# A change to a kernel

A Trainium2 kernel in Tile for eight cores. Each change is traced through the code before it is run; then its result is given, and at the end why.

## The inputs

From the reference program:

~~~python
D_MODEL = 1024
BATCH = 1
SEQ = 1024
DEPTH = 1
D_MIX = D_MODEL
SB_HEADS = 8
HEAD_DIM = 64
SB_WIDTH = SB_HEADS * HEAD_DIM
CONV_GROUPS = 8
CONV_WIDTH = D_MIX - SB_WIDTH
CONV_K = 3
SB_BLOCK = 128
N_KEYS = 128
N_EXPERTS = N_KEYS * N_KEYS
PEER_HEADS = 8
PEER_DK = 256
D_HALF = PEER_DK // 2
PEER_TOPK = 16
PEER_CHUNK = 128
EPS = 1e-6
kernel_name = "hymba_sb_conv_peer_block"
_drawn_inputs = setup_float32
def setup_float32(seed: int = 0) -> dict:
    key = jax.random.key(0)
    ks = jax.random.split(key, 14)
    f32 = jnp.float32
    nrm = lambda k, shape, s: jax.random.normal(k, shape, f32) * s
    gain = lambda k, shape: 1.0 + 0.02 * jax.random.normal(k, shape, f32)
    return {
        "x": jax.random.normal(ks[0], (BATCH, SEQ, D_MODEL), f32),
        "mix_norm_g": gain(ks[1], (DEPTH, D_MODEL)),
        "w_in": nrm(ks[2], (DEPTH, D_MODEL, 3 * SB_WIDTH + 3 * CONV_WIDTH), D_MODEL ** -0.5),
        "conv_w": nrm(ks[3], (DEPTH, CONV_K, CONV_WIDTH), 0.5),
        "conv_b": nrm(ks[4], (DEPTH, CONV_WIDTH), 0.02),
        "attn_out_g": gain(ks[5], (DEPTH, SB_WIDTH)),
        "conv_out_g": gain(ks[6], (DEPTH, CONV_WIDTH)),
        "w_out": nrm(ks[7], (DEPTH, D_MIX, D_MODEL), D_MIX ** -0.5),
        "ffn_norm_g": gain(ks[8], (DEPTH, D_MODEL)),
        "peer_wq": nrm(ks[9], (DEPTH, D_MODEL, PEER_HEADS * PEER_DK), D_MODEL ** -0.5),
        "peer_keys": nrm(ks[10], (DEPTH, 2, PEER_HEADS, N_KEYS, D_HALF), D_HALF ** -0.5),
        "peer_u": nrm(ks[11], (DEPTH, N_EXPERTS, D_MODEL), D_MODEL ** -0.5),
        "peer_v": nrm(ks[12], (DEPTH, N_EXPERTS, D_MODEL), 0.5),
        "final_norm_g": gain(ks[13], (D_MODEL,)),
    }
def setup_float32(seed=0):
    import zlib
    import numpy as np
    out = dict(_drawn_inputs(seed))
    spreads = {}
    factors = {}
    for name, (base, spread) in spreads.items():
        noise = np.random.default_rng([zlib.crc32(name.encode()), seed]).standard_normal(out[name].shape)
        drawn = base * np.exp(spread * noise) if base else spread * noise
        out[name] = __import__('jax').numpy.asarray(drawn.astype(out[name].dtype))
    for name, factor in factors.items():
        out[name] = (out[name] * factor).astype(out[name].dtype)
    return out
def setup_inputs():
    return {k: jnp.asarray(v).astype(jnp.bfloat16) for k, v in setup_float32(0).items()}
~~~

## The kernel

This version passes the check below.

~~~python
import concourse.bass as bass
from concourse import mybir
from concourse.kernels.custom_comms.mesh import tile_mesh_reducescatter_device
ACT = mybir.ActivationFunctionType
OP = mybir.AluOpType
BF = mybir.dt.bfloat16
F32 = mybir.dt.float32
I32 = mybir.dt.int32
AX = mybir.AxisListType
GROUPS = [list(range(8))]
def input_shard_spec():
    return {
        "peer_u": (None, ("core_a", "core_b", "hbm"), None),
        "peer_v": (None, ("core_a", "core_b", "hbm"), None),
    }
def kernel(tc, ins, outs):
    nc = tc.nc
    x_d = ins["x"][0]
    w_in_d = ins["w_in"][0]
    w_out_d = ins["w_out"][0]
    wq_d = ins["peer_wq"][0]
    keys_d = ins["peer_keys"][0]
    u_d = ins["peer_u"][0]
    v_d = ins["peer_v"][0]
    out_d = outs[0][0]
    pid = nc.sync.partition_id()
    def exchange(out_ap, in_ap, stream=None, **pat):
        with tc.collective(replica_groups=GROUPS, shared_outs=[out_ap], sems=1, stream=stream) as cc:
            (recv,) = cc.sems
            inc = cc.remote_dma_broadcast_einops(out_ap, in_ap, remote_sem=recv, **pat)
            cc.wait_inc(recv, inc, acquire=[out_ap])
    pers_cm = tc.sbuf_pool(name="pers", bufs=1)
    pers = pers_cm.__enter__()
    ps_cm = tc.psum_pool(name="psum", bufs=1)
    ps = ps_cm.__enter__()
    def mm_tile(shape=(128, 512), dt=F32):
        return ps.tile(list(shape), dt, name="mm", tag="mm", bufs=3)
    def ut_tile(shape=(128, 8, 128), dt=BF):
        return ps.tile(list(shape), dt, name="ut", tag="ut", bufs=2)
    def av_tile(shape=(128, 512), dt=F32):
        return ps.tile(list(shape), dt, name="av", tag="av", bufs=1)
    def w_tile(shape=(128, 512), dt=F32):
        return ps.tile(list(shape), dt, name="wps", tag="wps", bufs=2)
    def after(inst, target):
        tc.add_manual_dep(inst.ins, target.ins.name, mybir.DependencyInfo(mybir.DependencyClass.Sync, mybir.DependencyReason.DATA), reason="order")
    ut_cm = tc.sbuf_pool(name="utp", bufs=1, side="right")
    utp = ut_cm.__enter__()
    wsrc = pers.tile([128, 512], BF, name="wsrc")
    nc.vector.memset(wsrc[:], 0.0)
    negones = pers.tile([128, 128], BF, name="negones")
    nc.vector.memset(negones[:], -1.0)
    df = pers.tile([128, 128], F32, name="df")
    di = ii = pers.tile([128, 128], I32, name="ii")
    nc.gpsimd.iota(di[:], [[1, 128]], base=0, channel_multiplier=-1)
    nc.vector.tensor_copy(df[:], di[:])
    ident = pers.tile([128, 128], BF, name="ident")
    nc.vector.tensor_single_scalar(ident[:], df[:], 0.0, op=OP.is_equal)
    mhalf = pers.tile([128, 1], F32, name="mhalf")
    nc.vector.memset(mhalf[:], -0.5)
    nc.gpsimd.iota(ii[:], [[1, 128]], base=0, channel_multiplier=0)
    cmask = pers.tile([128, 128], BF, name="cmask")
    negL = pers.tile([128, 128], BF, name="negL")
    half2 = pers.tile([128, 2], BF, name="half2")
    pair = pers.tile([128, 128], F32, name="pair")
    identf = pers.tile([128, 128], F32, name="identf")
    iot = pers.tile([128, 128, 16], BF, name="iot")
    def consts_attention():
        nc.vector.tensor_single_scalar(cmask[:], df[:], 0.0, op=OP.is_gt)
        nc.vector.tensor_scalar(negL[:], df[:], 0.0, -1.0, op0=OP.is_le, op1=OP.mult)
        nc.vector.memset(half2[:], 0.0)
        nc.vector.memset(half2[0:64, 0:1], 1.0)
        nc.vector.memset(half2[64:128, 1:2], 1.0)
    def consts_iot(tmp):
        iob = tmp.tile([128, 128], BF, name="iob")
        nc.vector.tensor_copy(iob[:], ii[:])
        nc.vector.tensor_copy(iot[:], iob[:].unsqueeze(2).to_broadcast([128, 128, 16]))
    def consts_sel(tmp):
        nc.vector.memset(eps[:], 1e-6)
        pai = tmp.tile([128, 64], I32, name="pai")
        nc.gpsimd.iota(pai[:], [[0, 64]], base=0, channel_multiplier=1)
        nc.vector.tensor_scalar(pai[:], pai[:], 15, 2, op0=OP.bitwise_and, op1=OP.logical_shift_left)
        paf = tmp.tile([128, 64], F32, name="paf")
        iaf = tmp.tile([128, 64], F32, name="iaf")
        nc.vector.tensor_copy(paf[:], pai[:])
        nc.vector.tensor_copy(iaf[:], ii[:, 0:64])
        nc.vector.tensor_tensor(out=paf[:], in0=iaf[:], in1=paf[:], op=OP.subtract)
        for dq in range(4):
            nc.vector.tensor_single_scalar(sel[:, dq, :], paf[:], float(dq), op=OP.is_equal)
    def consts_pair(tmp):
        pmi = tmp.tile([64, 64], I32, name="pmi")
        nc.gpsimd.iota(pmi[:], [[0, 64]], base=0, channel_multiplier=1)
        nc.vector.tensor_single_scalar(pmi[:], pmi[:], 2, op=OP.logical_shift_right)
        pmf = tmp.tile([64, 64], F32, name="pmf")
        nc.vector.tensor_copy(pmf[:], pmi[:])
        iof = tmp.tile([64, 64], F32, name="iof")
        nc.vector.tensor_single_scalar(pmi[:], ii[0:64, 0:64], 2, op=OP.logical_shift_right)
        nc.vector.tensor_copy(iof[:], pmi[:])
        nc.vector.tensor_tensor(out=pair4[:], in0=iof[:], in1=pmf[:], op=OP.is_equal)
    def spread_gain_a(tmp):
        s4i = tmp.tile([4, 64], I32, name="s4i")
        nc.vector.tensor_single_scalar(s4i[:], ii[0:4, 0:64], 3, op=OP.bitwise_and)
        s4f = tmp.tile([4, 64], F32, name="s4f")
        nc.vector.tensor_copy(s4f[:], s4i[:])
        sel4 = tmp.tile([4, 64], BF, name="sel4")
        nc.vector.tensor_scalar(sel4[:], s4f[:], df[0:4, 0:1], 0.0, op0=OP.add, op1=OP.is_equal)
        return sel4
    def spread_gain_b(sel4):
        fgp = w_tile([64, 256])
        nc.tensor.matmul(fgp[:], lhsT=sel4[:], rhs=fraw[:], start=True, stop=True)
        nc.vector.tensor_copy(fg[:], fgp[:])
    UT = utp.tile([128, 16, 8, 128], BF, name="UT")
    xn_all = [utp.tile([128, 8, 8, 64], BF, name=f"xn_all{h}") for h in range(2)]
    xnT = [pers.tile([128, 8, 64], BF, name=f"xnT{h}") for h in range(2)]
    x1 = [pers.tile([128, 512], F32, name=f"x1_{h}") for h in range(2)]
    keysT = pers.tile([128, 16, 128], BF, name="keysT")
    fg = pers.tile([64, 256], BF, name="fg")
    sel = pers.tile([128, 4, 64], BF, name="sel")
    pair4 = pers.tile([64, 64], F32, name="pair4")
    eps = pers.tile([64, 1], F32, name="eps")
    dr_cm = tc.tile_pool(name="dram", bufs=1, space=bass.MemoryType.DRAM)
    dr = dr_cm.__enter__()
    x1d = [dr.tile([64, 1024], F32, name=f"x1d{h}") for h in range(2)]
    gT = pers.tile([128, 24], F32, name="gT")
    cT = pers.tile([128, 4], F32, name="cT")
    def rstd(ms, scale, rows):
        t = pers.tile([128, ms.shape[1]], F32, name="rs_t", tag="rs_t", bufs=4)
        r = pers.tile([128, ms.shape[1]], F32, name="rs_r", tag="rs_r", bufs=4)
        nc.vector.tensor_scalar(t[:rows], ms, scale, 1e-6, op0=OP.mult, op1=OP.add)
        nc.gpsimd.tensor_tensor(out=r[:rows], in0=t[:rows], in1=mhalf[:rows].to_broadcast([rows, ms.shape[1]]), op=OP.pow)
        return r
    mid_cm = tc.sbuf_pool(name="mid", bufs=1)
    mid = mid_cm.__enter__()
    wq = [mid.tile([128, 4, 2048], BF, name=f"wq{k}", offset=16384 * k) for k in range(2)]
    wout = mid.tile([128, 8, 1024], BF, name="wout", offset=32768)
    us_cm = tc.sbuf_pool(name="ustp", bufs=1, side="right", reuse_waits="tile")
    us = us_cm.__enter__()
    fc_cm = tc.sbuf_pool(name="frontC", bufs=1)
    fc = fc_cm.__enter__()
    fa_cm = tc.sbuf_pool(name="frontA", bufs=1)
    fa = fa_cm.__enter__()
    graw = fc.tile([24, 128], BF, name="graw")
    nc.scalar.dma_start(out=graw[0:8, :], in_=ins["mix_norm_g"][0].rearrange("(r f) -> r f", r=8))
    nc.scalar.dma_start(out=graw[8:16, :], in_=ins["ffn_norm_g"][0].rearrange("(r f) -> r f", r=8))
    nc.scalar.dma_start(out=graw[16:24, 0:64], in_=ins["attn_out_g"][0].rearrange("(r f) -> r f", r=8))
    nc.scalar.dma_start(out=graw[16:24, 64:128], in_=ins["conv_out_g"][0].rearrange("(r f) -> r f", r=8))
    fraw = fc.tile([4, 256], BF, name="fraw")
    nc.scalar.dma_start(out=fraw[:], in_=ins["final_norm_g"].rearrange("(q c) -> q c", q=4))
    craw = fc.tile([4, 128], BF, name="craw")
    nc.gpsimd.memset(craw[:], 0.0)
    xt = []
    def load_x(n):
        t = mid.tile([128, 1024], BF, name=f"xt{n}", offset=2048 * n)
        nc.sync.dma_start(out=t[:], in_=x_d[n * 128:(n + 1) * 128, :])
        xt.append(t)
    wS = fa.tile([128, 8, 3, 2, 64], BF, name="wS")
    w_in_v = w_in_d.rearrange("(c p) (s f) -> p c s f", p=128, s=6)
    def load_w(s):
        nc.sync.dma_start(out=wS[:, :, s % 3, s // 3, :], in_=w_in_v[:, :, s, bass.ds(pid * 64, 64)])
    load_x(0)
    load_x(1)
    load_w(0)
    load_w(3)
    load_x(2)
    load_x(3)
    load_w(1)
    load_w(4)
    x_own = [fc.tile([128, 512], BF, name=f"xown{h}") for h in range(2)]
    def load_own(h):
        for dh in range(2):
            nc.sync.dma_start(out=x_own[h][64 * dh:64 * dh + 64, :], in_=x_d[bass.ds(pid * 64 + 512 * h, 64), dh * 512:(dh + 1) * 512])
    load_own(1)
    load_w(2)
    load_w(5)
    nc.sync.dma_start(out=craw[0:3, 64:128], in_=ins["conv_w"][0][:, bass.ds(pid * 64, 64)])
    nc.sync.dma_start(out=craw[3:4, 64:128], in_=ins["conv_b"][:, bass.ds(pid * 64, 64)])
    selr = fa.tile([8, 4, 128], BF, name="selr")
    u_v = u_d.rearrange("(j e) d -> j e d", e=128)
    ust = []
    def load_u(j):
        t = us.tile([128, 1024], BF, name="ust", tag="ust", bufs=12)
        d = nc.sync.dma_start(out=t[:], in_=u_v[j])
        after(d, own["sent"] if j < 2 else own["qz"] if j < 3 else sqi[0])
        ust.append(t)
    load_own(0)
    def load_wout(r0, target=None):
        for part in range(2):
            d = nc.sync.dma_start(out=wout[64 * part:64 * part + 64, r0:r0 + 4], in_=w_out_d[512 * part + 64 * r0:512 * part + 64 * r0 + 256, :].rearrange("(r p) d -> p r d", p=64))
            if target:
                after(d, target)
    load_wout(0)
    kraw = us.tile([128, 2, 128], BF, name="kraw")
    wq_v = wq_d.rearrange("(c p) n -> p c n", p=128)
    def load_wq(c, target):
        after(nc.sync.dma_start(out=wq[c // 4][:, c % 4, :], in_=wq_v[:, c, :]), target)
    def load_rest():
        for two in range(2):
            after(nc.sync.dma_start(out=kraw[:, two, :], in_=keys_d[two][bass.ds(pid, 1)].rearrange("h n d -> n (h d)")), sqi[0])
        for j in range(3, 16):
            load_u(j)
    def ut_group(j, eng="v"):
        tp = ut_tile()
        for c in range(8):
            nc.tensor.transpose(tp[:, c, :], ust[j][:, c * 128:(c + 1) * 128], ident[:])
        if eng == "a":
            return nc.scalar.copy(UT[:, j], tp[:])
        return nc.vector.tensor_copy(UT[:, j], tp[:])
    def keys_group():
        tp = ut_tile([128, 2, 128])
        for k in range(2):
            nc.tensor.transpose(tp[:, k, :], kraw[:, k, :], ident[:])
        kpay = us.tile([128, 2, 128], BF, name="kpay")
        nc.vector.tensor_copy(kpay[:], tp[:])
        exchange(keysT[:].rearrange("p (r t) n -> p r t n", t=2), kpay[:], "out", repeat="R p t n -> S p R t n")
    ms_cm = tc.manual_schedule(engines={mybir.EngineType.PE, mybir.EngineType.DVE, mybir.EngineType.Activation})
    ms_cm.__enter__()
    def warm(n):
        wt = av_tile()
        for k in range(n):
            nc.tensor.matmul(wt[:], lhsT=negones[:], rhs=wsrc[:], start=True, stop=True)
    def gains():
        gps = ut_tile([128, 24])
        nc.tensor.transpose(gps[:], graw[:], ident[0:24, 0:24])
        nc.vector.tensor_copy(gT[:], gps[:])
    def conv_gains():
        gps = ut_tile([128, 4])
        nc.tensor.transpose(gps[:], craw[:], ident[0:4, 0:4])
        nc.vector.tensor_copy(cT[:], gps[:])
    g_mix, g_ffn, g_out = gT[:, 0:8], gT[:, 8:16], gT[:, 16:24]
    def table(func):
        d = pers.tile([128, 1], F32, name="tbl", tag="tbl", bufs=2)
        nc.scalar.activation(d[:], mhalf[:], func)
    def scale_w(g, cs=range(8)):
        for c in cs:
            w = wS[:, c, g]
            if c >= 5:
                nc.scalar.activation(w, w, ACT.Copy, scale=g_mix[:, c:c + 1])
            else:
                nc.vector.tensor_scalar(w, w, g_mix[:, c:c + 1], None, op0=OP.mult)
    xT = mid.tile([128, 8, 512], BF, name="xT", offset=16384)
    xa = mid.tile([128, 8, 8, 64], BF, name="xa", offset=24576)
    pj = [fc.tile([128, 1024], BF, name=f"pj{g}") for g in range(3)]
    ssq = [fa.tile([128, 4], F32, name="ss0")]
    rb = [fa.tile([128, 512], F32, name="rb0")]
    def xtr(n, eng="v"):
        tp = ut_tile()
        for c in range(8):
            nc.tensor.transpose(tp[:, c, :], xt[n][:, c * 128:(c + 1) * 128], ident[:])
        (nc.scalar.copy if eng == "a" else nc.vector.tensor_copy)(xT[:, :, n * 128:(n + 1) * 128], tp[:])
    def sqx(n, eng="a"):
        if eng == "p":
            junkp = fa.tile([128, 1024], BF, name="junkp", tag="junkp", bufs=1)
            nc.gpsimd.tensor_tensor_reduce(out=junkp[:], in0=xt[n][:], in1=xt[n][:], scale=1.0, scalar=0.0, op0=OP.mult, op1=OP.add, accum_out=ssq[n // 4][:, n % 4:n % 4 + 1])
            return
        acc = ssq[n // 4][:, n % 4:n % 4 + 1]
        if eng == "a":
            junk = fa.tile([128, 1024], BF, name="junk", tag="junk", bufs=1)
            nc.scalar.activation(junk[:], xt[n][:], ACT.Square, accum_out=acc)
        else:
            junkv = fa.tile([128, 1024], BF, name="junkv", tag="junkv", bufs=1)
            nc.vector.tensor_tensor_reduce(out=junkv[:], in0=xt[n][:], in1=xt[n][:], scale=1.0, scalar=0.0, op0=OP.mult, op1=OP.add, accum_out=acc)
    own = {}
    def own_a():
        junko = fa.tile([128, 512], BF, name="junko")
        own["ss"] = fa.tile([128, 1], F32, name="sso")
        nc.scalar.activation(junko[:], x_own[1][:], ACT.Square, accum_out=own["ss"][:])
    def own_b():
        spo = ut_tile([128, 1], F32)
        nc.tensor.matmul(spo[:], lhsT=pair[:], rhs=own["ss"][:], start=True, stop=True)
        ro = rstd(spo[:], 1.0 / 1024, 128)
        scale_w(2, (0, 1, 2))
        own["xs"] = fa.tile([128, 512], BF, name="xs")
        nc.vector.tensor_scalar(own["xs"][:], x_own[1][:], ro[:, 0:1], None, op0=OP.mult)
    def own_c():
        tp = ut_tile([128, 4, 128])
        for k in range(4):
            nc.tensor.transpose(tp[:, k, :], own["xs"][:, k * 128:(k + 1) * 128], ident[:])
        pay = fa.tile([128, 8, 64], BF, name="pay")
        own["sent"] = nc.scalar.copy(pay[:].rearrange("p (dh k) t -> p k dh t", dh=2), tp[:].rearrange("p k (dh t) -> p k dh t", dh=2))
        exchange(xa[:], pay[:], repeat="R p c t -> S p R c t")
        load_u(0)
        load_wout(4, own["sent"])
        load_u(1)
    rrow = {}
    def rows_a(th):
        rrow[th] = rstd(ssq[th][:], 1.0 / 1024, 128)
    def rows_a2(th):
        r = rrow[th]
        rhl = fa.tile([128, 8], BF, name="rhl", tag="rhl", bufs=2)
        nc.vector.tensor_copy(rhl[:, 0:4], r[:])
        nc.vector.tensor_tensor(out=rhl[:, 4:8], in0=r[:], in1=rhl[:, 0:4], op=OP.subtract)
        rrow[th] = rhl
    def rows_b(th):
        rhl = rrow[th]
        rTp = ut_tile([8, 128])
        nc.tensor.transpose(rTp[:], rhl[:], ident[:])
        rTs = fa.tile([8, 128], BF, name="rTs", tag="rTs", bufs=2)
        nc.vector.tensor_copy(rTs[:], rTp[:])
        rrow[th] = rTs
    def rows_c(th):
        rbp = w_tile()
        for k in range(4):
            nc.tensor.matmul(rbp[:, k * 128:(k + 1) * 128], lhsT=selr[:, k, :], rhs=rrow[th][:], start=True, stop=True)
        nc.scalar.copy(rb[th][:], rbp[:])
    pps = {}
    def proj_mm(th, g, hooks={}, cs=range(8), cols=None, order=None):
        if (th, g) not in pps:
            pps[th, g] = av_tile() if (th, g) == (0, 2) else mm_tile()
        p = pps[th, g]
        cols = cols or slice(0, 512)
        first, last = (order or range(8))[0], (order or range(8))[7]
        for c in (order or cs):
            if c in hooks:
                hooks[c](th)
            nc.tensor.matmul(p[:, cols], lhsT=wS[:, c, g].rearrange("p a b -> p (a b)"), rhs=xa[:, :, c, :] if th else xT[:, c, cols], start=(c == first), stop=(c == last))
    def proj_ev(th, g, part=None, half=None):
        lo, hi_ = (0, 512) if half is None else (256 * half, 256 * half + 256)
        sl = slice(th * 512 + lo, th * 512 + hi_)
        p = pps[th, g][:, lo:hi_]
        if th:
            if part == "q":
                own["qz"] = nc.vector.tensor_single_scalar(qz[0:64, sl], p[0:64], 0.125, op=OP.mult)
            elif part == "g":
                nc.vector.tensor_copy(pj[0][64:128, sl], p[64:128])
            else:
                nc.scalar.copy(pj[g][:, sl], p)
            return
        r = rb[0][:, lo:hi_]
        if part == "q":
            nc.vector.scalar_tensor_tensor(qz[0:64, sl], p[0:64], 0.125, r[0:64], op0=OP.mult, op1=OP.mult)
        elif part == "g":
            nc.vector.tensor_tensor(out=pj[0][64:128, sl], in0=p[64:128], in1=r[64:128], op=OP.mult)
        else:
            nc.vector.tensor_tensor(out=pj[g][:, sl], in0=p, in1=r, op=OP.mult)
    qz = fc.tile([128, 1024], BF, name="qz")
    nc.gpsimd.memset(qz[64:128, :], 0.0)
    vt = fc.tile([128, 8, 2, 64], BF, name="vt")
    def vtr(th):
        vps = w_tile([128, 4, 64], BF) if th else ut_tile([128, 4, 64])
        for k in range(4):
            n = 4 * th + k
            nc.tensor.transpose(vps[:, k, :], pj[2][0:64, n * 128:(n + 1) * 128], ident[0:64, 0:64])
        (nc.scalar.copy if th else nc.vector.tensor_copy)(vt[:, 4 * th:4 * th + 4], vps[:].unsqueeze(2).to_broadcast([128, 4, 2, 64]))
    consts_attention()
    nc.vector.tensor_single_scalar(identf[:], df[:], 0.0, op=OP.is_equal)
    nc.vector.tensor_copy(pair[:], identf[:])
    for po in (0, 64):
        nc.vector.tensor_copy(pair[po:po + 64, 64 - po:128 - po], identf[po:po + 64, po:po + 64])
    seltmp = fa.tile([8, 4], F32, name="seltmp")
    nc.vector.tensor_tensor(out=seltmp[:], in0=identf[0:8, 0:4], in1=identf[0:8, 4:8], op=OP.add)
    nc.vector.tensor_copy(selr[:], seltmp[:].unsqueeze(2).to_broadcast([8, 4, 128]))
    warm(8)
    xtr(0)
    sqx(0)
    xtr(1)
    sqx(1)
    gains()
    scale_w(0)
    sqx(2)
    xtr(2)
    sqx(3, "a")
    xtr(3)
    mix = [0, 5, 1, 6, 2, 7, 3, 4]
    proj_mm(0, 0, cols=slice(0, 256), order=mix)
    rows_a(0)
    scale_w(1, (5, 6, 7, 0, 1, 2, 3, 4))
    rows_a2(0)
    fb_cm = tc.sbuf_pool(name="frontB", bufs=1)
    fb = fb_cm.__enter__()
    send = fb.tile([128, 1024], BF, name="send")
    hi = slice(64, 128)
    u = fb.tile([128, 1026], BF, name="u")
    nc.vector.memset(u[hi, 0:2], 0.0)
    dg = fb.tile([128, 3, 128], BF, name="dg")
    def conv_taps():
        conv_gains()
        for k in range(3):
            nc.gpsimd.tensor_scalar(dg[hi, k, :], ident[hi, :], cT[hi, k:k + 1], None, op0=OP.mult)
    def conv_u(h):
        a, b = 512 * h, 512 * h + 512
        return (nc.gpsimd if h else nc.vector).tensor_tensor(out=u[hi, a + 2:b + 2], in0=pj[1][hi, a:b], in1=pj[2][hi, a:b], op=OP.mult)
    def conv_y(h):
        a, b = 512 * h, 512 * h + 512
        yp = w_tile()
        for k in range(3):
            nc.tensor.matmul(yp[:], lhsT=dg[hi, k, :], rhs=u[hi, a + k:b + k], start=(k == 0), stop=(k == 2))
        nc.vector.scalar_tensor_tensor(send[hi, a:b], yp[hi], cT[hi, 3:4], pj[0][hi, a:b], op0=OP.add, op1=OP.mult)
    conv_t = {}
    def conv_tap(out, k, bias):
        nc.scalar.activation(out, u[hi, 512 + k:1024 + k], ACT.Identity, scale=cT[hi, k:k + 1], bias=bias)
    def conv_a():
        y = rb[0][hi]
        t = conv_t["t"] = fa.tile([128, 1024], BF, name="junk", tag="junk", bufs=1)[:].bitcast(F32)[hi]
        conv_tap(y, 0, cT[hi, 3:4])
        conv_tap(t, 1, 0.0)
        nc.gpsimd.tensor_tensor(out=y, in0=y, in1=t, op=OP.add)
    def conv_b():
        y, t = rb[0][hi], conv_t["t"]
        conv_tap(t, 2, 0.0)
        nc.gpsimd.tensor_tensor(out=y, in0=y, in1=t, op=OP.add)
        nc.gpsimd.tensor_tensor(out=send[hi, 512:1024], in0=y, in1=pj[0][hi, 512:1024], op=OP.mult)
    kT = pj[1]
    sp, S = {}, {}
    k2 = fb.tile([128, 4, 128], BF, name="k2")
    def k2_copy(th):
        nc.sync.dma_start(out=k2[hi, 2 * th:2 * th + 2, :], in_=pj[1][0:64].rearrange("p (j two n) -> p j two n", two=2, n=128)[:, 2 * th:2 * th + 2, 1, :])
    def q2_copy():
        nc.sync.dma_start(out=qz[hi, 512:1024], in_=qz[0:64, 512:1024])
    def scores_mm(out, h, j, c0, **kw):
        cols = slice(512 * h + c0, 512 * h + 512)
        if h == 0:
            nc.tensor.matmul(out, lhsT=kT[:, j * 128:(j + 1) * 128], rhs=qz[:, cols], **kw)
        elif j % 2:
            nc.tensor.matmul(out, lhsT=k2[hi, j // 2, :], rhs=qz[hi, cols], **kw)
        else:
            nc.tensor.matmul(out, lhsT=kT[0:64, j * 128:(j + 1) * 128], rhs=qz[0:64, cols], **kw)
    def z1(h, *js):
        if h:
            for j in js:
                z_mm(h, j)
        for j in js:
            if not h:
                z_mm(h, j)
            z_one(h, j)
    zps = {}
    def z_mm(h, j):
        c0 = max(0, 128 * j - 512 * h)
        zps[h, j] = w_tile() if h == 0 and 0 < j < 3 else mm_tile()
        scores_mm(zps[h, j][:, c0:512], h, j, c0, start=True, stop=True)
    def z_one(h, j):
        nj = 4 * h + 4
        c0 = max(0, 128 * j - 512 * h)
        zp = zps[h, j]
        s_ = fb.tile([128, 512], BF, name="sp", tag="sp", bufs=8)
        nc.scalar.activation(s_[:, c0:512], zp[:, c0:512], ACT.Softplus)
        diag = j >= 4 * h
        if diag:
            nc.vector.tensor_tensor(out=s_[:, c0:c0 + 128], in0=s_[:, c0:c0 + 128], in1=cmask[:], op=OP.mult)
        sp[h, j] = (s_, c0, diag)
        if j == nj - 1:
            S[h, j - 1] = s_
        elif j > 0:
            prev = S[h, j]
            nxt = fb.tile([128, 512], BF, name="S", tag="S", bufs=6)
            e0 = c0
            if diag:
                e0 = c0 + 128
                nc.vector.tensor_copy(nxt[:, c0:e0], s_[:, c0:e0])
            if e0 < 512:
                nc.vector.tensor_tensor(out=nxt[:, e0:512], in0=prev[:, e0:512], in1=s_[:, e0:512], op=OP.add)
            S[h, j - 1] = nxt
    ats = {}
    lps = {}
    def lqk(h, *js):
        for j in js:
            c0 = sp[h, j][1]
            lps[h, j] = w_tile() if (h, j) == (0, 0) or (h and j % 2) else mm_tile()
            scores_mm(lps[h, j][:, c0:512], h, j, c0, start=True, stop=False)
    def logits(h, j):
        s_, c0, diag = sp[h, j]
        if (h, j) not in lps:
            lqk(h, j)
        lp = lps[h, j]
        if j < 4 * h + 3:
            c1 = sp[h, j + 1][1]
            nc.tensor.matmul(lp[:, c1:512], lhsT=negones[:], rhs=S[h, j][:, c1:512], start=False, stop=False)
        nc.tensor.matmul(lp[:, c0:512], lhsT=negL[:], rhs=s_[:, c0:512], start=False, stop=True)
        at = fb.tile([128, 512], BF, name="at", tag="at", bufs=6)
        nc.scalar.activation(at[:, c0:512], lp[:, c0:512], ACT.Exp)
        if diag:
            nc.vector.tensor_tensor(out=at[:, c0:c0 + 128], in0=at[:, c0:c0 + 128], in1=cmask[:], op=OP.min)
        ats[h, j] = at
    avp, avn = {}, {}
    def av(h, *js):
        for j in js:
            s_, c0, diag = sp[h, j]
            if h not in avp:
                avp[h] = av_tile()
            if h == 0:
                n = avn[h] = avn.get(h, 0) + 1
                nc.tensor.matmul(avp[h][:, c0:512], lhsT=vt[:, j].rearrange("p a b -> p (a b)"), rhs=ats[h, j][:, c0:512], start=(n == 1), stop=(n == 4))
            else:
                p = 1 - j % 2
                n = avn[p, h] = avn.get((p, h), 0) + 1
                nc.tensor.matmul(avp[h][64 * p:64 * p + 64, c0:512], lhsT=vt[:, j, 0, :], rhs=ats[h, j][:, c0:512], start=(n == 1), stop=(n == 4))
    rvs = []
    gf = fb.tile([128, 512], BF, name="gf")
    for dh in range(2):
        nc.sync.dma_start(out=gf[64 * dh:64 * dh + 64, :], in_=ins["ffn_norm_g"][0][dh * 512:(dh + 1) * 512].unsqueeze(0).to_broadcast([64, 512]))
    def exch_o(h):
        o = send[0:64, h * 512:(h + 1) * 512]
        if h:
            nc.scalar.copy(rb[0][0:64], avp[h][64:128])
            nc.vector.tensor_tensor(out=o, in0=avp[h][0:64], in1=rb[0][0:64], op=OP.add)
        else:
            nc.vector.tensor_copy(o, avp[h][0:64])
        rv = fb.tile([128, 8, 64], BF, name="rv", tag="rv", bufs=1)
        exchange(rv[:], send[:, h * 512:(h + 1) * 512], rearrange="R p (S t) -> S p R t")
        rvs.append(rv)
    sqi = []
    ogs = {}
    def ogain(h):
        rv = rvs[h]
        rg = fb.tile([128, 8, 64], BF, name="rg", tag="rg", bufs=1)
        nc.vector.tensor_tensor(out=rg[:], in0=rv[:], in1=g_out.unsqueeze(2).to_broadcast([128, 8, 64]), op=OP.mult)
        sq = fb.tile([128, 512], BF, name="at", tag="at", bufs=6)[:].rearrange("p (r t) -> p r t", r=8)
        sqi.append(nc.vector.tensor_tensor(out=sq, in0=rv[:], in1=rv[:], op=OP.mult))
        ogs[h] = rg, sq
    def oproj(h):
        rg, sq = ogs[h]
        sps = ut_tile([128, 2], F32)
        wps = [w_tile() for _ in range(2)]
        for r in range(8):
            for part in range(2):
                rows_ = slice(64 * part, 64 * part + 64)
                for dh in range(2):
                    nc.tensor.matmul(wps[part][64 * dh:64 * dh + 64, :], lhsT=rg[rows_, r, :], rhs=wout[rows_, r, dh * 512:(dh + 1) * 512], start=(r == 0), stop=(r == 7))
            if r == 1:
                for dh in range(2):
                    for r2_ in range(8):
                        nc.tensor.matmul(sps[64 * dh:64 * dh + 64], lhsT=sq[:, r2_, :], rhs=half2[:], start=(r2_ == 0), stop=(r2_ == 7))
        rr = rstd(sps[:], 1.0 / 512, 128)
        acc = x1[h]
        nc.vector.scalar_tensor_tensor(acc[:], wps[0][:], rr[:, 0:1], x_own[h][:], op0=OP.mult, op1=OP.add)
        nc.vector.scalar_tensor_tensor(acc[:], wps[1][:], rr[:, 1:2], acc[:], op0=OP.mult, op1=OP.add)
        for dh in range(2):
            nc.sync.dma_start(out=x1d[h][:, dh * 512:(dh + 1) * 512], in_=acc[64 * dh:64 * dh + 64, :])
    xnf = [fb.tile([128, 512], BF, name="xnf", tag="xnf", bufs=1) for h in range(2)]
    ss2s = {}
    def fnorm_a(h):
        acc = x1[h]
        junk2 = fa.tile([128, 1024], BF, name="junk", tag="junk", bufs=1)[:, 0:512]
        ss2 = fb.tile([128, 1], F32, name="ss2", tag="ss2", bufs=2)
        nc.scalar.activation(junk2, acc[:], ACT.Square, accum_out=ss2[:])
        ss2s[h] = ss2
    r2s = {}
    def fnorm_b(h):
        acc = x1[h]
        ss2 = ss2s[h]
        sp2 = w_tile([128, 1])
        nc.tensor.matmul(sp2[:], lhsT=pair[:], rhs=ss2[:], start=True, stop=True)
        r2s[h] = rstd(sp2[:], 1.0 / 1024, 128)
    def fnorm_c(h):
        acc, r2 = x1[h], r2s[h]
        nc.vector.scalar_tensor_tensor(xnf[h][:], acc[:], r2[:, 0:1], gf[:], op0=OP.mult, op1=OP.mult)
    def xntr(h):
        tp = w_tile([128, 4, 128], BF)
        for k in range(4):
            nc.tensor.transpose(tp[:, k, :], xnf[h][:, k * 128:(k + 1) * 128], ident[:])
        i = nc.vector.tensor_copy(xnT[h][:].rearrange("p (dh k) t -> p k dh t", dh=2), tp[:].rearrange("p k (dh t) -> p k dh t", dh=2))
        exchange(xn_all[h][:], xnT[h][:], repeat="R p c i -> S p R c i")
        return i
    def rows_b0(th):
        rows_b(th)
        own_b()
    own_a()
    table(ACT.Softplus)
    proj_mm(0, 0, cols=slice(256, 512), order=mix)
    proj_mm(0, 1, {7: rows_b0, 3: rows_c}, order=mix)
    scale_w(2, (5, 6))
    proj_mm(0, 2, cs=range(0, 2))
    own_c()
    scale_w(2, (7,))
    proj_mm(0, 2, cs=range(2, 3))
    proj_ev(0, 0, "q", 1)
    proj_ev(0, 1, None, 1)
    proj_ev(0, 0, "q", 0)
    proj_ev(0, 1, None, 0)
    scale_w(2, (3, 4))
    proj_ev(0, 0, "g")
    k2_copy(0)
    z1(0, 3, 2, 1, 0)
    conv_taps()
    proj_mm(0, 2, cs=range(3, 8))
    proj_ev(0, 2)
    conv_u(0)
    logits(0, 3)
    logits(0, 2)
    logits(0, 1)
    vtr(0)
    logits(0, 0)
    conv_y(0)
    proj_mm(1, 0, cs=range(0, 2))
    av(0, 0, 1, 2, 3)
    exch_o(0)
    proj_mm(1, 0, cs=range(2, 8))
    proj_ev(1, 0, "q")
    load_u(2)
    proj_ev(1, 0, "g")
    proj_mm(1, 1)
    proj_ev(1, 1)
    q2_copy()
    k2_copy(1)
    ut_group(0, "a")
    ogain(0)
    ut_group(1)
    oproj(0)
    load_rest()
    z1(1, 7, 6)
    ut_group(2)
    keys_group()
    fnorm_a(0)
    proj_mm(1, 2)
    proj_ev(1, 2)
    fnorm_b(0)
    fnorm_c(0)
    z1(1, 5, 4)
    ut_group(3, "a")
    z1(1, 3, 2)
    after(conv_u(1), xntr(0))
    ut_group(4, "a")
    z1(1, 1, 0)
    ut5 = ut_group(5)
    for c in range(4):
        load_wq(c, ut5)
    table(ACT.Exp)
    ut_group(6)
    lqk(1, 7, 6)
    logits(1, 7)
    logits(1, 6)
    conv_a()
    vtr(1)
    ut_group(7)
    lqk(1, 5, 4)
    logits(1, 5)
    ut_group(8)
    logits(1, 4)
    conv_b()
    ut_group(9)
    lqk(1, 3, 2)
    logits(1, 3)
    ut_group(10)
    logits(1, 2)
    ut_group(11)
    lqk(1, 1, 0)
    logits(1, 1)
    av(1, 3, 2, 7, 6)
    logits(1, 0)
    av(1, 5, 4)
    ut_group(12)
    ut_group(13)
    av(1, 1, 0)
    exch_o(1)
    ups = {}
    def up_mm(h, j):
        p = ups[h, j] = mm_tile()
        for c in range(8):
            nc.tensor.matmul(p[:], lhsT=UT[:, j, c, :], rhs=xn_all[h][:, :, c, :], start=(c == 0), stop=(c == 7))
    def up_ev(h, j):
        p = ups[h, j]
        nc.scalar.activation(G[:, j, 4 * h:4 * h + 4, :].rearrange("p q (r a) -> p r q a", r=8), p[:].rearrange("p (r q a) -> p r q a", r=8, q=4), ACT.Gelu_apprx_tanh)
    def up(h, j):
        up_mm(h, j)
        up_ev(h, j)
    up_mm(0, 0)
    ut_group(14)
    ut_group(15, "a")
    us_cm.__exit__(None, None, None)
    gp_cm = tc.sbuf_pool(name="gp", bufs=1, side="right", reuse_waits="tile")
    gp = gp_cm.__enter__()
    G = gp.tile([128, 16, 8, 128], BF, name="G")
    up_ev(0, 0)
    up(0, 1)
    ogain(1)
    consts_sel(fa)
    sel4 = spread_gain_a(fa)
    oproj(1)
    for c in range(4, 8):
        load_wq(c, sqi[1])
    fnorm_a(1)
    consts_pair(fa)
    consts_iot(fa)
    up(0, 2)
    up(0, 3)
    fnorm_b(1)
    fnorm_c(1)
    up(0, 4)
    xntr(1)
    spread_gain_b(sel4)
    up(0, 5)
    fb_cm.__exit__(None, None, None)
    fa_cm.__exit__(None, None, None)
    fc_cm.__exit__(None, None, None)
    gq_cm = tc.sbuf_pool(name="gq", bufs=1, side="right", reuse_waits="tile")
    gq = gq_cm.__enter__()
    qTt = gq.tile([128, 16, 128], BF, name="qTt")
    sc = gq.tile([128, 16, 128], F32, name="sc")
    sci = sc[:].bitcast(I32)
    def qproj(g):
        p = w_tile([128, 4, 128])
        for k in range(4):
            hc = g * 4 + k
            for h in range(2):
                for c in range(8):
                    nc.tensor.matmul(p[:, k, h * 64:(h + 1) * 64], lhsT=wq[c // 4][:, c % 4, hc * 128:(hc + 1) * 128], rhs=xnT[h][:, c, :], start=(c == 0), stop=(c == 7))
        nc.vector.tensor_copy(qTt[:, g * 4:(g + 1) * 4, :], p[:])
    def scores(g):
        p = ut_tile([128, 4, 128], F32)
        for k in range(4):
            hc = g * 4 + k
            nc.tensor.matmul(p[:, k, :], lhsT=qTt[:, hc, :], rhs=keysT[:, hc, :], start=True, stop=True)
        nc.vector.scalar_tensor_tensor(sci[:, g * 4:(g + 1) * 4, :], p[:].bitcast(I32), -128, ii[:].unsqueeze(1).to_broadcast([128, 4, 128]), op0=OP.bitwise_and, op1=OP.bitwise_or)
    qproj(0)
    for g in range(1, 4):
        qproj(g)
        scores(g - 1)
    up(0, 6)
    scores(3)
    ms_cm.__exit__(None, None, None)
    mid_cm.__exit__(None, None, None)
    late_cm = tc.sbuf_pool(name="late", bufs=1, reuse_waits="tile")
    late = late_cm.__enter__()
    V = late.tile([128, 16, 1024], BF, name="V")
    v_v = v_d.rearrange("(j e) d -> e j d", e=128)
    for j in range(0, 16, 4):
        nc.sync.dma_start(out=V[:, j:j + 4, :], in_=v_v[:, j:j + 4, :])
    wrt = [late.tile([128, 8, 16, 32], BF, name="wr", tag="wr", bufs=2) for _ in range(4)]
    rt_cm = tc.sbuf_pool(name="routing", bufs=1, reuse_waits="tile")
    rtp_ = rt_cm.__enter__()
    ws = [rtp_.tile([128, 128, 32], BF, name="ws", tag="ws", bufs=2) for _ in range(4)]
    vals = rtp_.tile([128, 16, 16], F32, name="vals")
    for hc in range(16):
        nc.vector.max(out=vals[:, hc, 0:8], in_=sc[:, hc, :])
        nc.vector.match_replace(out=sc[:, hc, :], in_to_replace=vals[:, hc, 0:8], in_values=sc[:, hc, :], imm_value=-3.0e38)
        nc.vector.max(out=vals[:, hc, 8:16], in_=sc[:, hc, :])
    vv = vals[:].rearrange("p (h two) k -> p h two k", two=2)
    vi = rtp_.tile([128, 16, 16], I32, name="vi")
    nc.vector.tensor_single_scalar(vi[:], vals[:].bitcast(I32), 127, op=OP.bitwise_and)
    viv = vi[:].rearrange("p (h two) k -> p h two k", two=2)
    i1s = rtp_.tile([128, 8, 16], I32, name="i1s")
    nc.vector.tensor_single_scalar(i1s[:], viv[:, :, 0, :], 7, op=OP.logical_shift_left)
    cand = rtp_.tile([128, 8, 16, 16], F32, name="cand")
    ci2 = sc[:].rearrange("p x n -> p (x n)").bitcast(I32)
    ci4 = ci2.rearrange("p (h a b) -> p h a b", h=8, a=16)
    off = rtp_.tile([128, 16], F32, name="off")
    nc.vector.tensor_copy(off[:], vals[:, :, 3])
    vo = rtp_.tile([128, 16, 16], F32, name="vo")
    nc.vector.tensor_tensor(out=vo[:], in0=vals[:], in1=off[:].unsqueeze(2).to_broadcast([128, 16, 16]), op=OP.subtract)
    vov = vo[:].rearrange("p (h two) k -> p h two k", two=2)
    nc.vector.tensor_single_scalar(vov[:, :, 0, :], vov[:, :, 0, :], 1.0 / 64, op=OP.add)
    B4 = [128, 8, 16, 16]
    nc.vector.tensor_tensor(out=cand[:], in0=vov[:, :, 0, :].unsqueeze(3).to_broadcast(B4), in1=vov[:, :, 1, :].unsqueeze(2).to_broadcast(B4), op=OP.add)
    nc.vector.tensor_tensor(out=ci4, in0=i1s[:].unsqueeze(3).to_broadcast(B4), in1=viv[:, :, 1, :].unsqueeze(2).to_broadcast(B4), op=OP.bitwise_or)
    cf = cand[:].rearrange("p h a b -> p (h a b)").bitcast(I32)
    nc.vector.scalar_tensor_tensor(cf, cf, -16384, ci2, op0=OP.bitwise_and, op1=OP.bitwise_or)
    best = rtp_.tile([128, 8, 16], F32, name="best")
    for hh in range(8):
        cv = cand[:, hh].rearrange("p a b -> p (a b)")
        nc.vector.max(out=best[:, hh, 0:8], in_=cv)
        nc.vector.match_replace(out=cv, in_to_replace=best[:, hh, 0:8], in_values=cv, imm_value=-3.0e38)
        nc.vector.max(out=best[:, hh, 8:16], in_=cv)
    bi = best[:].bitcast(I32)
    r1i = rtp_.tile([128, 128], I32, name="r1i")
    r2i = rtp_.tile([128, 128], I32, name="r2i")
    bif = bi.rearrange("p h k -> p (h k)")
    nc.vector.tensor_scalar(r1i[:], bif, 7, 127, op0=OP.logical_shift_right, op1=OP.bitwise_and)
    nc.vector.tensor_single_scalar(r2i[:], bif, 127, op=OP.bitwise_and)
    rt = rtp_.tile([128, 3, 128], BF, name="rt")
    nc.vector.tensor_copy(rt[:, 0, :], r1i[:])
    nc.vector.tensor_copy(rt[:, 1, :], r2i[:])
    ex = rtp_.tile([128, 8, 16], F32, name="ex")
    nc.vector.tensor_tensor(out=ex[:], in0=best[:], in1=best[:, :, 0:1].to_broadcast([128, 8, 16]), op=OP.subtract)
    th_ = rtp_.tile([128, 8, 16], F32, name="th_")
    nc.scalar.activation(th_[:], ex[:], ACT.Tanh, scale=0.5)
    nc.vector.tensor_scalar(ex[:], th_[:], -1.0, 1.0, op0=OP.mult, op1=OP.add)
    nc.vector.reciprocal(ex[:], ex[:])
    nc.vector.scalar_tensor_tensor(ex[:], th_[:], 1.0, ex[:], op0=OP.add, op1=OP.mult)
    sm = rtp_.tile([128, 8], F32, name="sm")
    nc.vector.tensor_reduce(out=sm[:], in_=ex[:], axis=AX.X, op=OP.add)
    nc.vector.reciprocal(sm[:], sm[:])
    nc.vector.tensor_tensor(out=rt[:, 2, :].rearrange("p (h k) -> p h k", h=8), in0=ex[:], in1=sm[:].unsqueeze(2).to_broadcast([128, 8, 16]), op=OP.mult)
    rtp = ut_tile([128, 3, 128])
    for k in range(3):
        nc.tensor.transpose(rtp[:, k, :], rt[:, k, :], ident[:])
    rT = rtp_.tile([128, 3, 128], BF, name="rT")
    nc.vector.tensor_copy(rT[:], rtp[:])
    wr = []
    for q in range(4):
        for t16 in range(2):
            o2 = rtp_.tile([128, 128, 16], BF, name="o2", tag="o2", bufs=2)
            o1 = rtp_.tile([128, 128, 16], BF, name="o1", tag="o1", bufs=2)
            tsl = slice(q * 32 + t16 * 16, q * 32 + t16 * 16 + 16)
            col = lambda k: rT[:, k, tsl].unsqueeze(1).to_broadcast([128, 128, 16])
            nc.vector.tensor_tensor(out=o2[:], in0=iot[:], in1=col(1), op=OP.is_equal)
            nc.vector.tensor_tensor(out=o1[:], in0=iot[:], in1=col(0), op=OP.is_equal)
            nc.vector.tensor_tensor(out=o1[:], in0=o1[:], in1=col(2), op=OP.mult)
            for t4 in range(4):
                wp = w_tile([128, 4, 128])
                for k in range(4):
                    nc.tensor.matmul(wp[:, k, :], lhsT=o2[:, :, t4 * 4 + k], rhs=o1[:, :, t4 * 4 + k], start=True, stop=True)
                tb = t16 * 16 + t4 * 4
                nc.scalar.copy(ws[q][:, :, tb:tb + 4].rearrange("p i t -> p t i"), wp[:])
        wrq = wrt[q]
        exchange(wrq[:].rearrange("p r j t -> p r (j t)"), ws[q][:].rearrange("p (s j) t -> p s (j t)", s=8), rearrange="R p S x -> S p R x")
        wr.append(wrq)
    rt_cm.__exit__(None, None, None)
    for h in range(2):
        for j in range(16):
            if h or j > 6:
                up(h, j)
    def gate(pc):
        q, o = pc // 2, (pc % 2) * 16
        g3 = G[:, :, pc, :].rearrange("p j (r a) -> p j r a", r=8)
        nc.vector.tensor_tensor(out=g3, in0=g3, in1=wr[q][:, :, :, o:o + 16].rearrange("p r j a -> p j r a"), op=OP.mult)
    for pc in range(4):
        gate(pc)
    gq_cm.__exit__(None, None, None)
    tail_cm = tc.sbuf_pool(name="tail", bufs=1, side="right", reuse_waits="tile")
    tail = tail_cm.__enter__()
    og_cm = tc.sbuf_pool(name="ogp", bufs=1, reuse_waits="tile")
    ogp = og_cm.__enter__()
    xqs = {}
    def load_x1(pc):
        h, pp = pc // 4, pc % 4
        xqs[pc] = tail.tile([64, 256], F32, name="x1q", tag="x1q", bufs=2)
        nc.sync.dma_start(out=xqs[pc][:], in_=x1d[h][16 * pp:16 * pp + 16, :].rearrange("t (q c) -> (t q) c", q=4))
    rps, pbs, stores = {}, {}, []
    def down(pc, dh, between=None):
        if dh == 0:
            pbs[pc] = tail.tile([128, 1024], BF, name="pb", tag="pb", bufs=3)
        pb = pbs[pc]
        o = 512 * dh
        if pc == 7 and dh == 1:
            for k in range(2):
                dp = mm_tile([128, 256])
                for j in range(16):
                    if k == 0 and j == 14:
                        between()
                    nc.tensor.matmul(dp[:], lhsT=G[:, j, pc, :], rhs=V[:, j, o + 256 * k:o + 256 * k + 256], start=(j == 0), stop=(j == 15))
                if k == 0:
                    nc.scalar.copy(pb[:, o:o + 256], dp[:])
                else:
                    pbs["end"] = nc.vector.tensor_copy(pb[:, o + 256:o + 512], dp[:])
            return
        dp = mm_tile()
        for j in range(16):
            if j == (12 if pc == 1 else 7) and between:
                between()
            nc.tensor.matmul(dp[:], lhsT=G[:, j, pc, :], rhs=V[:, j, o:o + 512], start=(j == 0), stop=(j == 15))
        if dh == 0:
            nc.scalar.copy(pb[:, 0:512], dp[:])
        else:
            nc.vector.tensor_copy(pb[:, 512:1024], dp[:])
    def spread(pc):
        rps[pc] = tail.tile([64, 256], BF, name="rp", tag="rp", bufs=2)
        tile_mesh_reducescatter_device(tc, rps[pc][:], pbs[pc][:], "R (S a) (q c) -> S (a q) c", {"q": 4}, replica_groups=GROUPS)
    def spread_half(pc, dh):
        if dh == 0:
            rps[pc] = tail.tile([128, 1024], BF, name="rl", tag="rl", bufs=1)
        sl = slice(512 * dh, 512 * dh + 512)
        exchange(rps[pc][:, sl], pbs[pc][:, sl], rearrange="R (S a) d -> S (R a) d")
    sss = {}
    def residual7():
        add = rps["sum"] = av_tile([64, 256])
        nc.tensor.matmul(add[:], lhsT=identf[0:64, 0:64], rhs=xqs[7][:], start=True, stop=False)
    def finish_a(pc):
        xq = xqs[pc]
        if pc == 7:
            xq = xqs[pc] = rps["sum"]
            for dq in range(4):
                nc.tensor.matmul(xq[:], lhsT=sel[:, dq, :], rhs=rps[pc][:, dq * 256:(dq + 1) * 256], start=False, stop=(dq == 3))
        else:
            nc.vector.tensor_tensor(out=xq[:], in0=rps[pc][:], in1=xq[:], op=OP.add)
        junk3 = tail.tile([64, 256], BF, name="junk3", tag="junk3", bufs=1)
        ss3 = tail.tile([64, 1], F32, name="ss3", tag="ss3", bufs=2)
        nc.scalar.activation(junk3[:], xq[:], ACT.Square, accum_out=ss3[:])
        if pc == 7:
            xg = rps["xg"] = tail.tile([64, 256], F32, name="xg")
            nc.vector.tensor_tensor(out=xg[:], in0=xq[:], in1=fg[:], op=OP.mult)
        sss[pc] = ss3
    def finish_b(pc):
        h, pp = pc // 4, pc % 4
        ss3 = sss[pc]
        sp3 = ut_tile([64, 1], F32)
        nc.tensor.matmul(sp3[:], lhsT=pair4[:], rhs=ss3[:], start=True, stop=True)
        r3 = tail.tile([64, 1], F32, name="r3", tag="r3", bufs=2)
        nc.scalar.activation(r3[:], sp3[:], ACT.Sqrt, scale=1.0 / 1024, bias=eps[:])
        nc.vector.reciprocal(r3[:], r3[:])
        ob = tail.tile([64, 256], BF, name="ob", tag="ob", bufs=2)
        if pc == 7:
            nc.vector.tensor_scalar(ob[:], rps["xg"][:], r3[:, 0:1], None, op0=OP.mult)
        else:
            nc.vector.scalar_tensor_tensor(ob[:], xqs[pc][:], r3[:, 0:1], fg[:], op0=OP.mult, op1=OP.mult)
        og = ogp.tile([64, 8, 256], BF, name="og", tag="og", bufs=2)
        halves = [slice(0, 32), slice(32, 64)] if pc == 7 else [slice(0, 64)]
        for ph in halves:
            exchange(og[ph], ob[ph], None if ph.start else "out", repeat="R p d -> S p R d")
        o_v = out_d.rearrange("(h r i) (q d) -> h i q r d", h=2, r=8, q=4)
        def store():
            return nc.sync.dma_start(out=o_v[h, 16 * pp:16 * pp + 16].rearrange("i q r d -> (i q) r d"), in_=og[:])
        if pc == 6:
            stores.append(store)
        else:
            for ph in halves:
                t0 = 16 * pp + ph.start // 4
                nc.sync.dma_start(out=o_v[h, t0:t0 + (ph.stop - ph.start) // 4].rearrange("i q r d -> (i q) r d"), in_=og[ph])
    ET = mybir.EngineType
    with tc.manual_schedule(engines={ET.PE, ET.DVE, ET.Activation}):
        load_x1(0)
        warm_r = tail.tile([64, 1], F32, name="warm_r")
        nc.scalar.activation(warm_r[:], eps[:], ACT.Sqrt)
        down(0, 0)
        down(0, 1)
        spread(0)
        for pc in range(1, 8):
            if pc in (1, 2, 3, 4):
                gate(pc + 3)
            load_x1(pc)
            down(pc, 0)
            finish_a(pc - 1)
            if pc == 7:
                spread_half(7, 0)
            down(pc, 1, lambda: finish_b(pc - 1))
            if pc == 7:
                spread_half(7, 1)
                after(stores[0](), pbs["end"])
            else:
                spread(pc)
        residual7()
        finish_a(7)
        finish_b(7)
    og_cm.__exit__(None, None, None)
    late_cm.__exit__(None, None, None)
    tail_cm.__exit__(None, None, None)
    gp_cm.__exit__(None, None, None)
    ut_cm.__exit__(None, None, None)
    ps_cm.__exit__(None, None, None)
    dr_cm.__exit__(None, None, None)
    pers_cm.__exit__(None, None, None)
~~~

## The check

Each version is built for the chip and then run in the instruction-level simulator with its race detector on. The run must end, and the outputs must be finite and agree with the reference within bounds. A version can fail by a data race, a semaphore race, a deadlock, NaN or inf, wrong values, a read of memory that it has not written, or a refusal by the build. The simulator fills memory that was never written with NaN and refuses most reads of bytes that still belong to an earlier tile. Tile gives a tile its slot at its first write; tiles of one tag take their slots in the order in which the code first writes them, while other ready work may be reordered; a deadlock over slots is found when the kernel is built.

## Change 1, to the kernel above

~~~diff
--- before.py
+++ after.py
@@ -96,18 +96,6 @@
         nc.vector.tensor_single_scalar(pmi[:], ii[0:64, 0:64], 2, op=OP.logical_shift_right)
         nc.vector.tensor_copy(iof[:], pmi[:])
         nc.vector.tensor_tensor(out=pair4[:], in0=iof[:], in1=pmf[:], op=OP.is_equal)
-    def spread_gain_a(tmp):
-        s4i = tmp.tile([4, 64], I32, name="s4i")
-        nc.vector.tensor_single_scalar(s4i[:], ii[0:4, 0:64], 3, op=OP.bitwise_and)
-        s4f = tmp.tile([4, 64], F32, name="s4f")
-        nc.vector.tensor_copy(s4f[:], s4i[:])
-        sel4 = tmp.tile([4, 64], BF, name="sel4")
-        nc.vector.tensor_scalar(sel4[:], s4f[:], df[0:4, 0:1], 0.0, op0=OP.add, op1=OP.is_equal)
-        return sel4
-    def spread_gain_b(sel4):
-        fgp = w_tile([64, 256])
-        nc.tensor.matmul(fgp[:], lhsT=sel4[:], rhs=fraw[:], start=True, stop=True)
-        nc.vector.tensor_copy(fg[:], fgp[:])
     UT = utp.tile([128, 16, 8, 128], BF, name="UT")
     xn_all = [utp.tile([128, 8, 8, 64], BF, name=f"xn_all{h}") for h in range(2)]
     xnT = [pers.tile([128, 8, 64], BF, name=f"xnT{h}") for h in range(2)]
@@ -143,8 +131,6 @@
     nc.scalar.dma_start(out=graw[8:16, :], in_=ins["ffn_norm_g"][0].rearrange("(r f) -> r f", r=8))
     nc.scalar.dma_start(out=graw[16:24, 0:64], in_=ins["attn_out_g"][0].rearrange("(r f) -> r f", r=8))
     nc.scalar.dma_start(out=graw[16:24, 64:128], in_=ins["conv_out_g"][0].rearrange("(r f) -> r f", r=8))
-    fraw = fc.tile([4, 256], BF, name="fraw")
-    nc.scalar.dma_start(out=fraw[:], in_=ins["final_norm_g"].rearrange("(q c) -> q c", q=4))
     craw = fc.tile([4, 128], BF, name="craw")
     nc.gpsimd.memset(craw[:], 0.0)
     xt = []
@@ -662,10 +648,11 @@
     up(0, 1)
     ogain(1)
     consts_sel(fa)
-    sel4 = spread_gain_a(fa)
     oproj(1)
     for c in range(4, 8):
         load_wq(c, sqi[1])
+    for q in range(4):
+        after(nc.sync.dma_start(out=fg[q:64:4, :], in_=ins["final_norm_g"][q * 256:(q + 1) * 256].unsqueeze(0).to_broadcast([16, 256])), sqi[1])
     fnorm_a(1)
     consts_pair(fa)
     consts_iot(fa)
@@ -675,7 +662,6 @@
     fnorm_c(1)
     up(0, 4)
     xntr(1)
-    spread_gain_b(sel4)
     up(0, 5)
     fb_cm.__exit__(None, None, None)
     fa_cm.__exit__(None, None, None)
~~~

### Trace

1. The diff, hunk by hunk.
   - Hunk 1 deletes `spread_gain_a` (tiles `s4i`, `s4f`, `sel4`, DVE work) and `spread_gain_b` (one `w_tile` of tag `wps`, one matmul, one DVE copy into `fg`).
   - Hunk 2 deletes the `fc` tile `fraw` [4, 256] BF and its load on the scalar queue.
   - Hunk 3 deletes the call `sel4 = spread_gain_a(fa)` and adds four sync DMAs into `fg[q:64:4, :]` from `final_norm_g`, each made to follow `sqi[1]`.
   - Hunk 4 deletes the call `spread_gain_b(sel4)`.

2. Leftover names. `fraw` was read only in `spread_gain_b`. `sel4` was made in `spread_gain_a` and read only in `spread_gain_b`; both definitions and both calls are gone. The tile `sel`, written by `consts_sel(fa)`, is a different name and is still filled. `ii` and `df` lose a reader and keep their writers. No dangling name remains.

3. What did `fg` hold before? `ii[0:4, 0:64]` is the column index m, and the code masks it with 3, giving m % 4. The other operand is `df[0:4, 0:1]`. `df` comes from an iota with pattern step 1 and channel multiplier -1, so `df[k, 0]` = -k. The test (m % 4) - k == 0 sets `sel4[k, m]` = 1 exactly where m % 4 = k. The matmul gives fgp[m, c] = sum over k of sel4[k, m] * fraw[k, c] = fraw[m % 4, c]. `fraw` is viewed with "(q c) -> q c" and q=4, so row k is `final_norm_g[256k : 256k + 256]`. Hence row m held quarter m % 4. The products are by 1 and 0, so the bf16 values survived unchanged.

4. What does `fg` hold now? For q = 0 the destination is partitions 0, 4, ..., 60, sixteen rows, from elements 0..255. For q = 1: partitions 1, 5, ..., 61, from 256..511. For q = 3: partitions 3, 7, ..., 63, from 768..1023. Over the four trips 4 * 16 = 64 distinct rows are written, each of 256 elements, and row m again holds quarter m % 4. The readers agree: `load_x1` lays rows out as "t (q c) -> (t q) c" with q=4, so row m is quarter m % 4 there too. Values are equal and no row is unwritten.

5. Is the strided destination legal? The stepping is in dim 0: step of four partitions, count 16; the second dim is 256 contiguous elements inside one row. The Trainium skill's SBUF page makes dim 0 step exactly one row for compute engines, but this instruction is a DMA. Its DMA page faults an SBUF-side pattern whose non-leading dim steps whole partitions, since the DGE takes the partition from dim 0 only. Here the partition step is in the leading dim, so the faulted form does not occur. The Trainium skill does not give a limit on the step of dim 0 in a DMA. That leaves a small residue on how the builder takes `q:64:4`; no printed line turns it into an error.

6. Source side. `ins["final_norm_g"]` is one-dimensional with 1024 elements. The slice has 256, `unsqueeze(0)` makes [1, 256], and `to_broadcast([16, 256])` makes [16, 256], which matches the destination. The `gf` load forms its source by the same kind of chain over `ffn_norm_g`. The DMA page states that a source may repeat while a destination must name each element once; within one DMA the sixteen rows are distinct. Both sides are bf16 by `setup_inputs` and `name="fg"` with BF, so no cast is asked of the sync queue. Each descriptor run is 512 bytes, and 16 rows over at most 16 engines is far below the descriptor limit.

7. Is each of the four writes ordered before the reads? The first read is in `finish_b(0)`, `fg[:]` as the last tensor of `scalar_tensor_tensor` on DVE, met in the second half of `down(1, 1)`. The later one is `in1=fg[:]` in `finish_a(7)`. Both read the full 64 rows under the same tile name and are coded after the DMAs. Tile tracks RAW, WAR and WAW per tile and emits the semaphores, DMA completion included. The question is whether interleaved rows could make the tracker drop a writer: if it compares exactly, the four are disjoint and the reader overlaps each; if it compares ranges, the four are serialized and the reader waits on the last. Both readings order every write before the read. There is no earlier access to `fg` to collide with, because its only former write is deleted.

8. Does the manual edge close a cycle? `after(d, sqi[1])` needs `sqi` to have two entries. `ogain(0)` appended entry 0 and `ogain(1)`, called two lines before `oproj(1)`, appended entry 1, so indexing succeeds. The edge waits on the DVE multiply of `rv` by itself, which waits on the receive started by `exch_o(1)`. Nothing in that chain waits for `fg`. The sync queue is not in the manual set, so its order comes from the scheduler, which follows dependencies; work coded ahead of these DMAs on sync, such as the x1d stores of `oproj(1)` and `load_wq(c, sqi[1])` for c 4..7, depends on nothing in them. The work coded after them does not feed `sqi[1]` either. No cycle is found.

9. Tag `wps` after losing one allocation. From `oproj(1)` the order was wps[0], wps[1], sp2, tp of `xntr`, fgp, then qproj(0). Now qproj(0) follows tp directly. With two slots, sp2 takes one after its `scalar_tensor_tensor` reader in `oproj(1)`, tp the other, qproj(0) the slot of sp2. sp2's reader is the first op of `rstd` in `fnorm_b(1)`, on DVE, coded well before `qproj(0)`. qproj(1) takes tp's slot, whose reader is the DVE copy inside `xntr(1)`. In the fixed PE and DVE orders each reader precedes what follows it, so no slot is held by a later instruction. `rstd`'s gpsimd step reads SBUF only, so it holds no PSUM slot.

10. Neighbours of the deleted instructions. On PE, the fgp matmul sat between the transposes of `xntr(1)` and `up(0, 5)`; `up(0, 5)` reads `UT` and `xn_all[0]` and takes an `mm` slot, none fed by fgp. On DVE, the deleted copy sat between `xntr(1)`'s copy and the evacuation of `qproj(0)`; that evacuation waits on its own matmuls. Among the waits deleted are those on `fraw`'s load and on `sel4`, and no other instruction used either.

11. Memory. `fc` shrinks by 512 bytes per partition and `fa` by about 640 before padding. `fg` remains in `pers`, which stays open until the last line, so the DMAs cannot land in a region already handed to `gq` or `late` after the `fa`, `fb`, `fc` exits. `mid` tiles use explicit offsets inside `mid` and are unaffected. No out-of-space case arises.

12. Weighing. No fault was found. The riskiest new access is the partition-stepped write `fg[q:64:4, :]`: its step lies in dim 0, its four trips cover all 64 rows with the same contents as the deleted matmul, and the reader `fg[:]` in `finish_b` is tracked against each. What remains is a refusal or mis-handling of the stepped slice by the builder, which no printed line shows. The forecast is a pass.

Verdict before the run: it passes the check (chance of passing: 87 in 100).

### Result

The version passed the check.

## Why change 1 passed

A near version read memory that it had not written, or went out of bounds:

~~~text
concourse.bass_interp.WorkerFailure: Worker process crashed during simulation: 1 (exit code 1), 2 (exit code 1), 3 (exit code 1), 4 (exit code 1), 5 (exit code 1), 6 (exit code 1), 7 (exit code 1), 8 (exit code 1)
Worker 1 raised ValueError: fg_132: access pattern [[1024, 16], [1, 1024]] at element offset 0, with 2-byte elements, spans bytes [0, 2048) of each partition, counted from the tensor's first byte there, but the tensor's bytes there are [0, 512). On trn2 a run past the end does not wrap into the next partition: it lands on whatever is allocated after the tensor in the same one. Keep the access inside the tensor, or allocate one tensor that covers the whole range
[cut]
~~~

From that version to this one:

~~~diff
--- before.py
+++ after.py
@@ -652,5 +652,6 @@
     for c in range(4, 8):
         load_wq(c, sqi[1])
-    after(nc.sync.dma_start(out=fg[:].rearrange("(a q) c -> a q c", q=4), in_=ins["final_norm_g"].rearrange("(q c) -> q c", q=4).unsqueeze(0).to_broadcast([16, 4, 256])), sqi[1])
+    for q in range(4):
+        after(nc.sync.dma_start(out=fg[q:64:4, :], in_=ins["final_norm_g"][q * 256:(q + 1) * 256].unsqueeze(0).to_broadcast([16, 256])), sqi[1])
     fnorm_a(1)
     consts_pair(fa)
~~~

The risky point is how the rows of `fg` are reached. Row m must hold quarter m % 4 of `final_norm_g`, so rows four apart take the same 256 elements. The passing lines write `out=fg[q:64:4, :]` in four DMAs: the partition step of four sits in dim 0, count 16, and the other dim is 256 contiguous elements, 512 bytes, inside one row.

The near version asked for the same bytes in one DMA through `fg[:].rearrange("(a q) c -> a q c", q=4)`. There q is a later dim that steps whole partitions, and it merged with c into `[1, 1024]`: the message gives `[[1024, 16], [1, 1024]]`, bytes [0, 2048) of a partition where the tensor has [0, 512).

The deciding rule is on the Trainium skill's DMA page: the partition comes from dim 0 only, and a later step runs on inside the same partition. The message reports the second half, a run past the row's end that does not wrap into the next partition. Slicing by q keeps that step out of the later dims.

The four trips cover 4 * 16 = 64 rows with the contents that `sel4` and `fraw` used to give, and `fg` is in `pers`, open to the end. The first reader is in `finish_b(0)`, after the writes in code and on the same tile.

The trace in hindsight. The forecast was right. Step 5 decided it, setting the partition step in dim 0 against the faulted later-dim form; steps 3 and 4 showed equal contents. Recounted: 16 rows per DMA, 64 in all, 512-byte runs; `fa` loses 256 + 256 + 128 = 640 bytes and `fc` 512 before padding. Step 5's residue, how the builder takes `q:64:4`, and the doubt in step 7 over interleaved rows rested on no printed line; the simulator pass settles both for the check, and the chip was not run.

To carry over. When a compute-engine spread over partitions is replaced by DMAs into an SBUF tile, check that every partition step of the destination lies in dim 0 and that the remaining dims stay within one row's bytes.
